# Re-planned on-chip layout of the chunk-solve buffers, with earlier loads for the first full tile and the solve's scratch moved to PSUM

A Trainium2 kernel in raw Bass, reviewed for correctness before it was run.

## The reference

~~~python
import jax, jax.numpy as jnp
from jax import lax
import numpy as np
D_MODEL = 1024
BATCH = 1
SEQ = 1024
DEPTH = 1
DEC_BATCH = 8
DEC_SEQ = 4
PAST_LEN = 8192
PAGE_SIZE = 128
N_META = 16
CONV_CH = D_MODEL // 2
SCONV_K = 3
GDN_HEADS = 4
GDN_DK = 128
GDN_DV = 128
GDN_CONV_K = 4
CHUNK = 64
FFN_HIDDEN = 4 * D_MODEL
EPS = 1e-6
QKV_W = GDN_HEADS * (2 * GDN_DK + GDN_DV)
O_B = 0
O_C = O_B + CONV_CH
O_H = O_C + CONV_CH
O_QKV = O_H + CONV_CH
O_G = O_QKV + QKV_W
O_A = O_G + GDN_HEADS * GDN_DV
O_BETA = O_A + GDN_HEADS
IN_W = O_BETA + GDN_HEADS
MIX_W = CONV_CH + GDN_HEADS * GDN_DV
kernel_name = 'hymba_shortconv_gated_deltanet_step'
def rmsnorm(x, g):
    xf = x.astype(jnp.float32)
    y = xf * lax.rsqrt(jnp.mean(xf * xf, axis=-1, keepdims=True) + EPS)
    return (y * g.astype(jnp.float32)).astype(x.dtype)
def l2norm(x):
    return x * lax.rsqrt(jnp.sum(x * x, axis=-1, keepdims=True) + EPS)
def causal_dwconv(x, buf, w):
    xp = jnp.concatenate([buf.astype(x.dtype), x], axis=1)
    y = lax.conv_general_dilated(xp, w[:, None, :].astype(x.dtype), window_strides=(1,), padding='VALID',
                                 dimension_numbers=('NWC', 'WIO', 'NWC'), feature_group_count=x.shape[-1])
    return y, xp[:, xp.shape[1] - (w.shape[0] - 1):]
def chunk_len(t):
    return CHUNK if t % CHUNK == 0 else t
def gated_delta_chunked(q, k, v, g, beta, state, chunk):
    b, t, h, _ = q.shape
    dv = v.shape[-1]
    n = t // chunk
    def blocks(a):
        a = a.reshape((b, n, chunk, h) + a.shape[3:])
        return jnp.moveaxis(jnp.moveaxis(a, 1, 0), 2, 3)
    qc, kc, vc, gc, bc = blocks(q), blocks(k), blocks(v), blocks(g), blocks(beta)
    G = jnp.cumsum(gc, axis=-1)
    idx = jnp.arange(chunk)
    causal = idx[:, None] >= idx[None, :]
    strict = idx[:, None] > idx[None, :]
    decay = jnp.exp(jnp.where(causal, G[..., :, None] - G[..., None, :], -jnp.inf))
    kb = kc * bc[..., None]
    lower = jnp.where(strict, jnp.einsum('nbhid,nbhjd->nbhij', kb, kc) * decay, 0.0)
    eye = jnp.eye(chunk, dtype=jnp.float32)
    rhs = jnp.concatenate([vc * bc[..., None], kb * jnp.exp(G)[..., None]], axis=-1)
    sol = lax.linalg.triangular_solve(eye + lower, rhs, left_side=True, lower=True)
    u, w = sol[..., :dv], sol[..., dv:]
    qk = jnp.einsum('nbhid,nbhjd->nbhij', qc, kc) * decay
    q_dec = qc * jnp.exp(G)[..., None]
    g_last = G[..., -1]
    k_dec = kc * jnp.exp(g_last[..., None] - G)[..., None]
    def step(S, xs):
        u_i, w_i, qk_i, qd_i, kd_i, gl_i = xs
        v_new = u_i - jnp.einsum('bhcd,bhde->bhce', w_i, S)
        o_i = jnp.einsum('bhcd,bhde->bhce', qd_i, S) + jnp.einsum('bhij,bhje->bhie', qk_i, v_new)
        S = S * jnp.exp(gl_i)[..., None, None] + jnp.einsum('bhcd,bhce->bhde', kd_i, v_new)
        return S, o_i
    S, o = lax.scan(step, state, (u, w, qk, q_dec, k_dec, g_last))
    o = jnp.moveaxis(jnp.moveaxis(o, 3, 2), 0, 1).reshape(b, t, h, dv)
    return o, S
def hybrid_layer(h, buf_a, buf_qkv, ssm, segments, norm_mix, w_in, conv_a_w, conv_qkv_w, a_log, dt_bias,
                 gdn_norm, w_out, norm_ffn, w_up, w_down):
    f32 = jnp.float32
    bsz, t, _ = h.shape
    xn = rmsnorm(h, norm_mix)
    z = xn @ w_in
    conv_out, new_a = causal_dwconv(z[..., O_C:O_H] * z[..., O_H:O_QKV], buf_a, conv_a_w)
    y_a = z[..., O_B:O_C] * conv_out
    qkv, new_qkv = causal_dwconv(z[..., O_QKV:O_G], buf_qkv, conv_qkv_w)
    qkv = jax.nn.silu(qkv.astype(f32))
    nq = GDN_HEADS * GDN_DK
    q = l2norm(qkv[..., :nq].reshape(bsz, t, GDN_HEADS, GDN_DK)) * (GDN_DK ** -0.5)
    k = l2norm(qkv[..., nq:2 * nq].reshape(bsz, t, GDN_HEADS, GDN_DK))
    v = qkv[..., 2 * nq:].reshape(bsz, t, GDN_HEADS, GDN_DV)
    g = -jnp.exp(a_log.astype(f32)) * jax.nn.softplus(z[..., O_A:O_BETA].astype(f32) + dt_bias.astype(f32))
    beta = jax.nn.sigmoid(z[..., O_BETA:IN_W].astype(f32))
    S = ssm.astype(f32)
    outs = []
    start = 0
    for seg in segments:
        sl = slice(start, start + seg)
        o_s, S = gated_delta_chunked(q[:, sl], k[:, sl], v[:, sl], g[:, sl], beta[:, sl], S, chunk_len(seg))
        outs.append(o_s)
        start += seg
    o = jnp.concatenate(outs, axis=1)
    gate = z[..., O_G:O_A].reshape(bsz, t, GDN_HEADS, GDN_DV).astype(f32)
    o = rmsnorm(o, gdn_norm) * jax.nn.silu(gate)
    y_b = o.reshape(bsz, t, GDN_HEADS * GDN_DV).astype(h.dtype)
    h = h + jnp.concatenate([y_a, y_b], axis=-1) @ w_out
    u = jax.nn.relu(rmsnorm(h, norm_ffn) @ w_up)
    h = h + (u * u) @ w_down
    return h, new_a, new_qkv, S.astype(ssm.dtype)
def setup_inputs(seed: int = 0) -> dict:
    key = jax.random.key(seed)
    ks = jax.random.split(key, 20)
    nrm = jax.random.normal
    f32 = jnp.float32
    x_prompt = nrm(ks[0], (BATCH, SEQ, D_MODEL), f32)
    x_sample = nrm(ks[1], (DEC_BATCH, DEC_SEQ, D_MODEL), f32)
    state_conv_a = nrm(ks[2], (DEPTH, DEC_BATCH, SCONV_K - 1, CONV_CH), f32)
    state_conv_qkv = nrm(ks[3], (DEPTH, DEC_BATCH, GDN_CONV_K - 1, QKV_W), f32)
    state_ssm = 0.3 * nrm(ks[4], (DEPTH, DEC_BATCH, GDN_HEADS, GDN_DK, GDN_DV), f32)
    meta_tokens = nrm(ks[5], (N_META, D_MODEL), f32)
    norm_mix = 1.0 + 0.02 * nrm(ks[6], (DEPTH, D_MODEL), f32)
    w_in = nrm(ks[7], (DEPTH, D_MODEL, IN_W), f32) * D_MODEL ** -0.5
    conv_a_w = nrm(ks[8], (DEPTH, SCONV_K, CONV_CH), f32) * SCONV_K ** -0.5
    conv_qkv_w = nrm(ks[9], (DEPTH, GDN_CONV_K, QKV_W), f32) * GDN_CONV_K ** -0.5
    a_log = jnp.log(jax.random.uniform(ks[10], (DEPTH, GDN_HEADS), f32, 1.0, 16.0))
    dt = jnp.exp(jax.random.uniform(ks[11], (DEPTH, GDN_HEADS), f32, np.log(1e-3), np.log(1e-1)))
    dt_bias = dt + jnp.log(-jnp.expm1(-dt))
    gdn_norm = 1.0 + 0.02 * nrm(ks[12], (DEPTH, GDN_DV), f32)
    w_out = nrm(ks[13], (DEPTH, MIX_W, D_MODEL), f32) * MIX_W ** -0.5
    norm_ffn = 1.0 + 0.02 * nrm(ks[14], (DEPTH, D_MODEL), f32)
    w_up = nrm(ks[15], (DEPTH, D_MODEL, FFN_HIDDEN), f32) * D_MODEL ** -0.5
    w_down = nrm(ks[16], (DEPTH, FFN_HIDDEN, D_MODEL), f32) * FFN_HIDDEN ** -0.5
    norm_final = 1.0 + 0.02 * nrm(ks[17], (D_MODEL,), f32)
    return {'x_prompt': x_prompt, 'x_sample': x_sample, 'state_conv_a': state_conv_a,
            'state_conv_qkv': state_conv_qkv, 'state_ssm': state_ssm, 'meta_tokens': meta_tokens,
            'norm_mix': norm_mix, 'w_in': w_in, 'conv_a_w': conv_a_w, 'conv_qkv_w': conv_qkv_w,
            'a_log': a_log, 'dt_bias': dt_bias, 'gdn_norm': gdn_norm, 'w_out': w_out,
            'norm_ffn': norm_ffn, 'w_up': w_up, 'w_down': w_down, 'norm_final': norm_final}
def reference(x_prompt, x_sample, state_conv_a, state_conv_qkv, state_ssm, meta_tokens, norm_mix, w_in,
              conv_a_w, conv_qkv_w, a_log, dt_bias, gdn_norm, w_out, norm_ffn, w_up, w_down, norm_final):
    bp, tp, _ = x_prompt.shape
    bs, ts, _ = x_sample.shape
    meta = jnp.broadcast_to(meta_tokens[None].astype(x_prompt.dtype), (bp, N_META, D_MODEL))
    hp = jnp.concatenate([meta, x_prompt], axis=1)
    hs = x_sample
    pa, pq, ps, sa, sq, ss = [], [], [], [], [], []
    for l in range(DEPTH):
        lw = (norm_mix[l], w_in[l], conv_a_w[l], conv_qkv_w[l], a_log[l], dt_bias[l], gdn_norm[l],
              w_out[l], norm_ffn[l], w_up[l], w_down[l])
        hp, a_p, q_p, s_p = hybrid_layer(
            hp, jnp.zeros((bp, SCONV_K - 1, CONV_CH), x_prompt.dtype),
            jnp.zeros((bp, GDN_CONV_K - 1, QKV_W), x_prompt.dtype),
            jnp.zeros((bp, GDN_HEADS, GDN_DK, GDN_DV), state_ssm.dtype), (N_META, tp), *lw)
        hs, a_s, q_s, s_s = hybrid_layer(hs, state_conv_a[l], state_conv_qkv[l], state_ssm[l], (ts,), *lw)
        pa.append(a_p); pq.append(q_p); ps.append(s_p)
        sa.append(a_s.astype(state_conv_a.dtype)); sq.append(q_s.astype(state_conv_qkv.dtype)); ss.append(s_s)
    y_prompt = rmsnorm(hp, norm_final)[:, N_META:]
    y_sample = rmsnorm(hs, norm_final)
    return (y_prompt, y_sample, jnp.stack(pa), jnp.stack(pq), jnp.stack(ps), jnp.stack(sa), jnp.stack(sq), jnp.stack(ss))
_drawn_inputs = setup_inputs
def setup_inputs(seed=0):
    import zlib
    import numpy as np
    out = dict(_drawn_inputs(seed))
    spreads = {}
    factors = {'gdn_norm': 8.0, 'norm_ffn': 3.591, 'norm_final': 2.87}
    for name, (base, spread) in spreads.items():
        noise = np.random.default_rng([zlib.crc32(name.encode()), seed]).standard_normal(out[name].shape)
        drawn = base * np.exp(spread * noise) if base else spread * noise
        out[name] = __import__('jax').numpy.asarray(drawn.astype(out[name].dtype))
    for name, factor in factors.items():
        out[name] = (out[name] * factor).astype(out[name].dtype)
    return out
~~~

## The kernel before

This version passed the check below.

Parts that the change does not touch are left out, as marked.

~~~python
from contextlib import ExitStack
import numpy as np
import concourse.bass as bass
from concourse import mybir
ALU = mybir.AluOpType
ACT = mybir.ActivationFunctionType
AX = mybir.AxisListType
F32 = mybir.dt.float32
F32R = mybir.dt.float32r
P = 128
D = 1024
KT = D // P
SEQ, META, NSEQ, LSEQ = 1024, 16, 8, 4
NH = 4
CONV = D // 2
QKVW = NH * 3 * P
FFN = 4 * D
EPS = 1e-6
NS = NSEQ * LSEQ
C0 = NS + META
NT = 1 + SEQ // P
TOK = C0 + SEQ
PRM = TOK - NS
GROUPS = [(0, C0 + 2 * P), (C0 + 2 * P, 3 * P), (C0 + 5 * P, 3 * P)]
GTILES = [(0, 1, 2), (3, 4, 5), (6, 7, 8)]
KEPT = NS + SEQ
KEPT_GROUPS = [(0, NS + 2 * P), (NS + 2 * P, 3 * P), (NS + 5 * P, 3 * P)]
O_B, O_C, O_H, O_QKV = 0, CONV, 2 * CONV, 3 * CONV
O_G = O_QKV + QKVW
O_A = O_G + NH * P
FAR_BELOW = -1e30
SOLVED, SOLVED_SMALL = 32, 16
LEVELS = (5, 6)
IN_TILES = ([("k", h, O_QKV + NH * P + P * h) for h in range(NH)] + [("q", h, O_QKV + P * h) for h in range(NH)]
            + [("v", h, O_QKV + 2 * NH * P + P * h) for h in range(NH)] + [("gate", h, O_G + P * h) for h in range(NH)]
            + [x for i in range(CONV // P) for x in (("C", i, O_C + P * i), ("H", i, O_H + P * i), ("B", i, O_B + P * i))])
N_IN = len(IN_TILES)
N_OUT = D // P
N_MIX = N_IN + N_OUT
FB = 4
NB = FFN // (FB * P)
HALF, PART = KEPT // 2, KEPT // 4
PAIRS = D // (2 * P)
PRODUCTS = [("A11", "B11", ((0, 0, 1), (1, 1, 1))), ("A12", "B21", ((0, 0, 1),)), ("S1", "T1", ((1, 0, -1), (1, 1, 1))),
            ("S2", "T2", ((1, 1, 1),)), ("S3", "T3", ((0, 1, -1), (1, 1, 1))), ("S4", "B22", ((0, 1, 1),)),
            ("A22", "T4", ((1, 0, 1),))]
READS = [len(x[2]) for x in PRODUCTS]
NP = len(PRODUCTS)
OPS = ("B11", "T1", "B21", "B22", "T2", "T3", "T4")
# ... lines 50 to 53 left out
def constants():
# ... lines 55 to 63 left out
    main[:16, 2 * P + 2 * C0:] = np.tile(np.eye(8), (2, 1))
# ... lines 65 to 75 left out
def build(nc, x_prompt, x_sample, state_conv_a, state_conv_qkv, state_ssm, meta_tokens, norm_mix, w_in,
# ... lines 77 to 80 left out
    with ctx:
        NY = 5
        SLOT = TOK * 4
        R1 = 16512
        RK = R1 + 16 * SLOT
        RYA = RK + 8 * SLOT
        RQ = RK + 4 * SLOT
        RG = RK + 20 * SLOT
        RING = RK + 24 * SLOT
        RZ = RING + 6 * 4096
        ZB = 4448
        RS = RZ + 2 * ZB
# ... lines 93 to 95 left out
        def small(name, shape):
# ... lines 97 to 100 left out
            at["small"] += (size + 31) // 32 * 32
            assert at["small"] <= 229368, name
            return t
        def sem(name):
            return ctx.enter_context(nc.semaphore(name))
        ps_pair = [ctx.enter_context(nc.psum_tensor(f"banks{i}", [P, 2, 512], F32)) for i in range(4)]
# ... lines 107 to 119 left out
        OPB = 2 * (FB // 2) * HALF * 4
# ... lines 121 to 138 left out
        sq_l = [place(f"squares_low{i}", [P, TOK], F32R, RYA + (4 + i) * SLOT) for i in range(2)]
        NROW = 3 * NH
        pick = place("pick", [P, 2 * NROW], F32R, RYA + 6 * SLOT)
        ssr = place("ss_rows", [NROW, 3 * P], F32, RYA + 7 * SLOT)
        cm = small("c_main", [P, 2 * P + 2 * C0 + 2 * NH])
        eye, upper = cm[:, 0:P], cm[:, P:2 * P]
        upper_s, same_s = cm[0:C0, 2 * P:2 * P + C0], cm[0:C0, 2 * P + C0:2 * P + 2 * C0]
        fold_ab = cm[0:16, 2 * P + 2 * C0:]
        one = small("one", [P, 1])
        mhalf = small("minus_half", [P, 1])
        tq = small("tq", [P, QKVW // P, 28])
        ta = small("ta", [P, CONV // P, 19])
        tn = small("tn", [P, 16])
        gn = small("gdn_norm_col", [P, 1])
        al = small("a_log_b", [P, NH])
        dtb = small("dt_bias_b", [P, NH])
        last_in = [small(f"last_in{i}", [P, 27]) for i in range(2)]
        last_out = [small(f"last_out{i}", [27, P]) for i in range(2)]
        ssx = small("ssx", [P, NT])
        rx = small("rx", [P, NT])
        ab = small("ab", [P, NT, 2 * NH])
        sc = {n: small(n, [P, NT, NH]) for n in
              ("g", "beta", "gneg", "eg", "egl", "eglb", "nk", "rk", "c", "p", "kd_s", "rq_s", "sso", "fo", "tmp")}
        g_seq = small("g_seq", [P, NSEQ, NH])
        eg_seq = small("eg_seq", [P, NSEQ, NH])
        HB = NH * P * 4
        HC = NH * C0 * 4
        FREE = 1152
        At = place("At", [P, NH * P], F32, FREE)
        X = place("X", [P, NH * P], F32, FREE + HB)
        qk = place("qk", [P, NH * P], F32, FREE + 3 * HB)
        Y = [place(f"Y{i}", [P, NH * P], F32, FREE + (4 + i) * HB) for i in range(2)]
        kg = place("kg", [P, NH * P], F32, FREE + 2 * HB)
        kd = place("kd", [P, NH * P], F32, FREE + 6 * HB)
        cg = place("c_levels", [P, P], F32, FREE + 7 * HB)
        ahead_big = place("ahead_big", [P, P], F32, FREE + 7 * HB + 512)
        assert FREE + 7 * HB + 1024 <= R1
        lev = {k: cg[:, P // 2 * i:P // 2 * (i + 1)] for i, k in enumerate(LEVELS)}
        SB = SOLVED * SOLVED
        blocks = place("blocks", [P, SB], F32, FREE)
        inverse = place("inverse", [P, SB], F32, FREE + 3 * HB)
        outer = place("outer", [P, SB // 4], F32, FREE + 5 * HB)
        NB0 = NH * C0 // SOLVED_SMALL
        SB0 = SOLVED_SMALL * SOLVED_SMALL
        blocks0 = place("blocks0", [NB0, SB0], F32, FREE + 6 * HB)
        inverse0 = place("inverse0", [NB0, SB0], F32, FREE + 6 * HB + 4 * SB0)
        outer0 = place("outer0", [NB0, SB0 // 4], F32, FREE + 2 * HB)
        Dm = [place(f"decay{i}", [P, NH * P], F32, RG + i * HB) for i in range(2)]
        At_s = [place(f"At_spilled{i}", [P, NH * P], F32, RG + (2 + i) * HB) for i in range(2)]
        gate = [place(f"gate_row{i}", [P, TOK], F32, RG + i * SLOT) for i in range(2)]
        vn = place("vn", [P, NH * P], F32, RG + 2 * SLOT)
        wn = place("wn", [P, NH * P], F32, RG + 2 * SLOT + HB)
        pb = {k: place(f"pairs{k}", [P, NH * P], F32, RG + 2 * SLOT + (2 + i) * HB) for i, k in enumerate(LEVELS)}
        ahead_small = place("ahead_small", [P, C0], F32, RG + 2 * SLOT + 4 * HB)
        assert 4 * HB + 4 * C0 <= 2 * SLOT
        qk0 = place("qk0", [C0, NH * C0], F32, RG + 2 * SLOT + HB)
        RV = RK + 16 * SLOT
        vnew = place("v_new", [P, NH * P], F32, RV)
        ob = place("o_tok", [P, NH * P], F32, RV + HB)
        t1 = place("qs_scaled", [P, NH * P], F32, RV + 2 * HB)
        ybt = place("yb_full", [P, NH, P], F32, RV + 3 * HB)
        S = place("S", [P, NH * P], F32, RV + 4 * HB)
        vt = place("v_tile", [P, NH, P], F32, RV + 5 * HB)
        gt = [place(f"gate_tile{i}", [P, NH, P], F32, RV + (6 + i) * HB) for i in range(2)]
        assert 8 * HB <= 4 * SLOT
        SSs = [place(f"S_sample{i}", [P, 2, NSEQ, P], F32, RYA + (2 + 4 * i) * SLOT) for i in range(2)]
        vm = [place(f"v_masked{i}", [C0, NSEQ, P], F32, RYA + (1 + 4 * i) * SLOT) for i in range(2)]
        wsT = place("ws_feat", [P, NH, C0], F32, RYA)
        qsT = place("qs_feat", [P, NH, C0], F32, RYA + HC)
        wq = place("wq_sample", [P, NH, NSEQ, 2 * LSEQ], F32, RYA + 2 * HC)
        Y0 = place("Y_t0", [C0, NH * C0], F32, RYA + 2 * HC + 1024)
        assert 3 * HC + 1024 <= SLOT
        kd0 = place("kd_t0", [C0, NH * P], F32, RYA + 4 * SLOT)
        v_meta = place("v_meta", [C0, NH * P], F32, RYA + 4 * SLOT + HB)
        def scratch(name, shape):
            return nc.dram_tensor(name, shape, F32, kind="Internal").ap()
        BP = SOLVED * P + SOLVED
        BP0 = SOLVED_SMALL * C0 + SOLVED_SMALL
        At_d, X_d, Y_d = [scratch(n, [(NT - 1) * NH * P // SOLVED, BP]) for n in ("At_kept", "X_kept", "Y_kept")]
        At0_d, Y0_d = [scratch(n, [NB0, BP0]) for n in ("At0_kept", "Y0_kept")]
        D_d = scratch("decay_kept", [NT - 1, P, NH * P])
        v_d = scratch("v_kept_rows", [NH, P, TOK])
        gate_d = scratch("gate_kept_rows", [NH, P, TOK])
        xs = place("x_slice", [P, NT, P], F32, RZ)
        xs0 = place("x_slice0", [P, NT, P], F32, FREE)
        hsq = place("h_squares", [P, TOK], F32, RZ + NT * P * 4)
        ROW = KEPT * 4
        u_row = [place(f"u_row{i}", [P, KEPT], F32, a) for i, a in enumerate(
            [RK + NP * OPB, RK + NP * OPB + ROW, FREE, FREE + ROW, FREE + 2 * ROW, RZ])]
        assert NP * OPB + 2 * ROW <= 16 * SLOT and ROW <= NT * P * 4
        s_tmp = [place(f"w_sum{i}", [P, FB // 2, P], F32, FREE + 3 * ROW + 1024 * i) for i in range(2)]
        assert FREE + 3 * ROW + 2048 <= R1
        u_h = place("u_last_high", [P, FB, KEPT], F32R, R1)
        u_l = place("u_last_low", [P, FB, KEPT], F32R, R1 + FB * ROW)
        wx_h = [place(f"w_last_high{i}", [P, FB, 2 * P], F32R, R1 + 2 * FB * ROW + 8192 * i) for i in range(PAIRS)]
        wx_l = [place(f"w_last_low{i}", [P, FB, 2 * P], F32R, R1 + 2 * FB * ROW + 8192 * i + 4096) for i in range(PAIRS)]
        assert 2 * FB * ROW + 8192 * PAIRS <= 16 * SLOT
        nfin = place("norm_final_b", [P, D], F32, RK)
        yt = [place(f"y_tok{i}", [P, D], F32, RK + 4096 * (1 + i)) for i in range(NY)]
        assert 4096 * (1 + NY) <= NP * OPB
        LAST_GROUPS = (1, 2, 0)
        FIN = [t for g in LAST_GROUPS for t in GTILES[g]]
        def fin_bank(r):
            return 0 if r == NT - 1 else 4 + 2 * (r % 2)
        O_BANK, S_BANK, L_BANK, M_BANK = 4, 5, 6, 7
        s_norm = sem("s_norm"); s_row = sem("s_row"); s_xin = [sem(f"s_xin{i}") for i in range(5)]; s_const = sem("s_const")
        x_sq = sem("x_sq"); x_pow = sem("x_pow"); x_ms = sem("x_ms"); x_scaled = sem("x_scaled")
        x_turned = sem("x_turned"); x_high = sem("x_high"); x_low = sem("x_low")
        set_ones = sem("set_ones"); rows_turned = sem("rows_turned"); rows_kept = sem("rows_kept")
        ab_hi = sem("ab_hi"); ab_lo = sem("ab_lo"); ab_made = sem("ab_made"); ab_kept = sem("ab_kept")
        ab_turned = sem("ab_turned"); ab_tok = sem("ab_tok"); ab_act = sem("ab_act"); g_ready = sem("g_ready")
        g_summed = sem("g_summed"); g_kept = sem("g_kept"); g_exp = sem("g_exp")
        w_load = [sem("w_load0"), sem("w_load1")]
# ... lines 252 to 264 left out
        gathered = sem("gathered"); gathered0 = sem("gathered0"); inverse_set = sem("inverse_set")
        solved = sem("solved"); solved_turned = sem("solved_turned"); solved0 = sem("solved0")
        pb_zero = sem("pb_zero"); zeroed = sem("zeroed")
        x_sent = sem("x_sent"); y_sent = sem("y_sent"); y0_sent = sem("y0_sent"); y0_load = sem("y0_load")
        v_sent = sem("v_sent"); gate_sent = [sem("gate_sent0"), sem("gate_sent1")]
        at_load = sem("at_load"); x_load = sem("x_load"); y_load = [sem("y_load0"), sem("y_load1")]
# ... lines 271 to 280 left out
        ss_decayed = sem("ss_decayed"); vm_made = sem("vm_made"); ss_made = sem("ss_made"); ss_kept = sem("ss_kept")
        x_slice = [sem("x_slice0"), sem("x_slice1")]; x_slice_t = sem("x_slice_t"); x_slice_kept = sem("x_slice_kept")
        hg_high_s = sem("hg_high_s"); hg_low_s = sem("hg_low_s"); h_sq = sem("h_sq")
        h_sum = sem("h_sum"); rstd_b = sem("rstd_b"); rstd_mid = sem("rstd_mid")
# ... lines 285 to 299 left out
        def dve_reads_to(n):
            return 3 * (sum(not a for a in act_reads[:n]) + max(0, n - N_IN))
        def has_last(n):
            return IN_TILES[n][0] in ("k", "q", "v", "H")
        N_LAST = sum(has_last(n) for n in range(N_IN))
        PER_UP, PER_DOWN = 3 * FB, NP * PAIRS
# ... lines 306 to 330 left out
        UNIT_BANKS, UNIT_READ = unit_tables()
# ... lines 332 to 346 left out
        def splits_before(n):
# ... lines 348 to 350 left out
            whole, part = (k - FB) // (FB + PAIRS), (k - FB) % (FB + PAIRS)
            extra = whole * PAIRS + max(0, part - FB)
            return n + (NP - 1) * min(extra, (NB - 1) * PAIRS)
        def up_half(b, i):
# ... lines 355 to 367 left out
        HALF_FREE = half_releases()
        def up_half_free(b, i):
            return max(HALF_FREE[up_half(b, i) - 2, j] for j in range(4))
        def set_free(b, s):
            return HALF_FREE[set_half(b, s) - 2, s % 4]
# ... lines 373 to 383 left out
        OPS_PER_BLOCK = NP * (FB // 2)
        def op_count(b, j, name):
            return OPS_PER_BLOCK * b + NP * j + OPS.index(name) + 1
        T_ORDER = ("T1", "T2", "T3", "T4")
# ... lines 388 to 402 left out
        SQUARE_AFTER = {2: 3, 4: 4, 5: 5, 7: 6, 8: 7, 9: 8}
        SCALE_AFTER = {5: 3, 6: 4, 7: 5, 9: 6, 10: 7, 11: 8}
        TURN_AHEAD = 5
# ... lines 406 to 422 left out
        def kept_tile(d, t):
            n = NH * P // SOLVED
            return d[n * (t - 1):n * t, :].rearrange("(h b) f -> h (b f)", h=NH)[:, 0:P * P]\
                .rearrange("h (j i) -> j h i", i=P)
        def kept_tile0(d):
            return d.rearrange("(h b) f -> h (b f)", h=NH)[:, 0:C0 * C0].rearrange("h (j i) -> j h i", i=C0)
        def kept_blocks(d, size, width):
            return d[:, 0:size * width].rearrange("n (i c) -> n i c", c=width)[:, :, 0:size]
        ROWS_AT = 18
        KK_AT = ROWS_AT + 1
        SMALL_SOLVE = (28, 29)
        SOLVE = {30: 3, 31: 3, 32: 3, 33: 3, 34: 3, 35: 3, 36: 5, 37: 5, 38: 3}
        TILE0 = {"k": 30, "w": 35, "sample": (36, 37), "v": 39, "use": 40, "next": 41, "states": 42, "turn": 46, "gate": 50}
        FIRST_ROUND, NEXT_ROUND, STEPS = 42, 47, 5
        LAST_PREPARED = NEXT_ROUND + STEPS * (NT - 2) - 1
        LAST_LAST = 12
        TURN_H = {57: 17, 67: 20, 77: 23, 82: 26}
# ... lines 440 to 455 left out
        def _(sp):
# ... lines 457 to 484 left out
            def slice_x(f):
# ... lines 486 to 489 left out
                else:
                    sp.wait_ge(x_slice_t, 3 * f)
                cols, dst = slice(P * f, P * f + P), xs if f else xs0
                sp.dma_start(dst[0:NS, 0, :], xs_v[:, cols]).then_inc(x_slice[f % 2], 16)
                sp.dma_start(dst[:, 1:NT, :], xp_v[:, :, cols]).then_inc(x_slice[f % 2], 16)
# ... lines 495 to 502 left out
            def gather(t):
                sp.wait_ge(at_sent[t % 2], 16 * (t // 2 + 1))
                if t == 0:
                    sp.dma_start(blocks0[:, :].rearrange("n (j i) -> n j i", i=SOLVED_SMALL),
                                 kept_blocks(At0_d, SOLVED_SMALL, C0)).then_inc(gathered0, 16)
                else:
                    n = NH * P // SOLVED
                    r = slice(n * (t - 1), n * t)
                    sp.dma_start(blocks[r, :].rearrange("n (j i) -> n j i", i=SOLVED),
                                 kept_blocks(At_d[r, :], SOLVED, P)).then_inc(gathered, 16)
            def step(u):
                n, g = u // 3, u % 3
                if g == 0 and n == 1:
                    sp.dma_start(cg[:, :], c_gdn[:, 0:P]).then_inc(s_levels, 16)
                    sp.dma_start(ahead_big[:, :], c_gdn[:, P:2 * P]).then_inc(s_ahead, 16)
                    sp.dma_start(ahead_small[:, :], c_gdn[:, 2 * P:2 * P + C0]).then_inc(s_ahead, 16)
                    sp.wait_ge(pb_zero, 2)
                    sp.dma_start(kept_tile0(Y0_d), h3(pb[6][0:C0, 0:NH * C0])).then_inc(zeroed, 16)
                if g == 1 and 2 <= n < NT + 1:
                    sp.dma_start(kept_tile(X_d, n - 1), h3(pb[6][:, :])).then_inc(zeroed, 16)
                    sp.dma_start(kept_tile(Y_d, n - 1), h3(pb[6][:, :])).then_inc(zeroed, 16)
                if KK_AT <= u < KK_AT + NT:
                    t = u - KK_AT
                    if t:
                        spill_decay(t)
                    spill_at(t)
                    if t:
                        gather(t - 1)
                if u == KK_AT + NT:
                    gather(NT - 1)
                if u == SMALL_SOLVE[-1]:
                    sp.wait_ge(solved0, 1)
                    sp.wait_ge(zeroed, 16 * (2 * NT - 1))
                    sp.dma_start(kept_blocks(Y0_d, SOLVED_SMALL, C0),
                                 blocks0[:, :].rearrange("n (j i) -> n j i", i=SOLVED_SMALL)).then_inc(y0_sent, 16)
                if u == TILE0["k"]:
                    sp.wait_ge(norms_mid, 2)
                    for h in range(NH):
                        sp.dma_start(SSs[h // 2][:, h % 2, :, :], ssm_v[:, h, :, :]).then_inc(s_states, 16)
                    sp.wait_ge(y0_sent, 16)
                    sp.dma_start(h3(Y0[:, :]), kept_tile0(Y0_d)).then_inc(y0_load, 16)
                if g == 2 and n >= 9 and IN_TILES[n - 1][0] == "v":
                    h = IN_TILES[n - 1][1]
                    sp.wait_ge(silu_done, n)
                    sp.dma_start(v_d[h], vf[:, h, :]).then_inc(v_sent, 16)
                if g == 2 and n >= 1 and n - 1 < LAST_LAST and has_last(n - 1):
                    send_last(n - 1)
                if g == 2 and IN_TILES[n][0] == "gate":
                    h = IN_TILES[n][1]
                    sp.wait_ge(acc_read_act, 3 * n + 3)
                    sp.dma_start(gate_d[h], gate[h % 2][:, :]).then_inc(gate_sent[h % 2], 16)
                if u == max(SOLVE):
                    sp.wait_ge(solved, 1)
                    sp.wait_ge(zeroed, 16 * (2 * NT - 1))
                    sp.dma_start(kept_blocks(X_d, SOLVED, P),
                                 inverse[:, :].rearrange("n (j i) -> n j i", i=SOLVED)).then_inc(x_sent, 16)
                    sp.wait_ge(solved_turned, 1)
                    sp.wait_ge(zeroed, 16 * (2 * NT - 1))
                    sp.dma_start(kept_blocks(Y_d, SOLVED, P),
                                 blocks[:, :].rearrange("n (j i) -> n j i", i=SOLVED)).then_inc(y_sent, 16)
                if TILE0["states"] <= u < TILE0["states"] + NH:
                    h = u - TILE0["states"]
                    sp.wait_ge(ss_kept, 2 * (h + 1))
                    sp.dma_start(ssm_out_v[:, h, :, :], SSs[h // 2][:, h % 2, :, :]).then_inc(out_sent, 16)
                if u == LAST_PREPARED:
                    slice_x(0)
                if u - 1 in TURN_H:
                    send_last(TURN_H[u - 1])
            for n in range(N_IN + 3):
                load(n)
                if n == 0:
                    sp.dma_start(x_big[:, 2:5, :], xp_v[:, 2:5, :]).then_inc(s_xin[3], 16)
                    sp.dma_start(x_big[:, 5:8, :], xp_v[:, 5:8, :]).then_inc(s_xin[4], 16)
                if n >= 3:
                    for u in range(3 * (n - 3), 3 * (n - 3) + 3):
                        step(u)
            for n in range(N_IN + 3, N_MIX):
                if n == N_IN + 4:
                    sp.wait_ge(s_kept, NT)
                    sp.dma_start(new_ssm_prompt.rearrange("l b h d e -> d (l b h) e"), h3(S[:, :])).then_inc(s_out, 16)
                if n > N_IN + 3:
                    slice_x(n - N_IN - 3)
                load(n)
            for f in range(N_MIX - N_IN - 3, N_OUT):
                slice_x(f)
            def load_item(n, b, i, down):
                sp.wait_ge(w_low, splits_before(n - 1))
                if down:
# ... lines 591 to 619 left out
        def _(pool):
# ... lines 621 to 680 left out
            def identities():
                pool.memset(inverse[:, :], 0.0).then_inc(inverse_set, 1)
                pool.memset(inverse0[:, :], 0.0).then_inc(inverse_set, 1)
                pool.wait_ge(inverse_set, 2)
                pool.memset(inverse[:, 0:SB:SOLVED + 1], 1.0).then_inc(inverse_set, 1)
                pool.memset(inverse0[:, 0:SB0:SOLVED_SMALL + 1], 1.0).then_inc(inverse_set, 1)
            def power(t):
# ... lines 688 to 705 left out
            for n in range(N_IN):
# ... lines 707 to 720 left out
                for u in range(3 * n, 3 * n + 3):
# ... lines 722 to 724 left out
                    if u == TILE0["sample"][-1]:
                        decay_states(0)
                        decay_states(1)
                    if u == TILE0["use"]:
                        decay_states(2)
                        decay_states(3)
# ... lines 731 to 795 left out
        def _(act):
# ... lines 797 to 896 left out
                        for b in range(2):
                            act.wait_ge(d_sent[b], 16 * (NT // 2))
                            act.wait_ge(at_sent[b], 16 * (NT // 2 + 1 - b))
                    if i >= 2 and g == 0:
                        act.wait_ge(gate_sent[i % 2], 16 * (i // 2))
                    act.wait_ge(acc_done, 3 * n + g + 1)
                    act.activation(gate[i % 2][:, c0:c0 + w], bank[:, 0:w], ACT.Silu).then_inc(acc_read_act, 1)
                if kind == "C":
                    if i == 0:
                        act.wait_ge(conv_done, 3 * NH)
                        act.wait_ge(last_cols, 3 * NH)
                    else:
                        act.wait_ge(acc_read_dve, dve_reads_to(n))
                    act.wait_ge(acc_done, 3 * n + g + 1)
                    act.activation(z[0][:, c0:c0 + w], bank[:, 0:w], ACT.Copy).then_inc(acc_read_act, 1)
            def conv_high(n, g):
                i = IN_TILES[n][1]
                c0, w = KEPT_GROUPS[g]
                if i == 2 and g == 0:
                    act.wait_ge(out_sent, 16 * NH)
                act.wait_ge(acc_read_dve, dve_reads_to(n) + g + 1)
                act.activation(ya_h[:, i, c0:c0 + w], z[1][:, c0:c0 + w], ACT.Copy).then_inc(ya_high_s, 1)
            def decay_exp(t):
                c, d = rows(t), Dm[t % 2] if t else qk0
                act.wait_ge(g_diff, t + 1)
                act.activation(heads(d, c), heads(d, c), ACT.Exp).then_inc(d_exp, 1)
            def load_solved(t):
                if t == 1:
                    act.wait_ge(x_sent, 16)
                    act.wait_ge(y_sent, 16)
                act.wait_ge(at_sent[t % 2], 16 * (t // 2 + 1))
                act.dma_start(h3(At[:, :]), kept_tile(At_d, t)).then_inc(at_load, 16)
                act.dma_start(h3(X[:, :]), kept_tile(X_d, t)).then_inc(x_load, 16)
            def load_turned(t):
                act.dma_start(h3(Y[t % 2][:, :]), kept_tile(Y_d, t)).then_inc(y_load[t % 2], 16)
            def load_decay(t):
                act.wait_ge(d_sent[t % 2], 16 * ((t + 1) // 2))
                act.dma_start(qk[:, :], D_d[t - 1]).then_inc(d_load, 16)
            def load_v(t):
                o, c = tile_cols(t)
                if t == 1:
                    act.wait_ge(v_sent, 16 * NH)
                    act.wait_ge(v_turned, 1)
                act.dma_start(vt[:, :, :], v_d[:, :, o:o + c].rearrange("h p c -> p h c")).then_inc(v_load, 16)
            def load_gate(t):
                o, c = tile_cols(t)
                if t == 0:
                    act.wait_ge(v_sent, 16 * NH)
                    act.wait_ge(v_turned, 1)
                    for b in range(2):
                        act.wait_ge(gate_sent[b], 32)
                act.dma_start(gt[t % 2][:, :, 0:c], gate_d[:, :, o:o + c].rearrange("h p c -> p h c"))\
                   .then_inc(gate_load[t % 2], 16)
            def keep_v_scaled(t):
                c = rows(t)
                act.wait_ge(v_turned, t + 1)
                if t:
                    act.wait_ge(v_made, t)
                for h in range(NH):
                    hs = slice(P * h, P * h + P)
                    ins = act.activation(vn[0:c, hs], ps[M_BANK if t else O_BANK][0:c, hs], ACT.Copy,
                                         scale=sc["nk"][0:c, t, h:h + 1])
                ins.then_inc(vn_kept, 1)
            def keep_w(t):
                act.wait_ge(w_made, t + 1)
                if t == 0:
                    act.wait_ge(q_beside, 1)
                    made = ps[O_BANK][:, 0:NH * C0].rearrange("p (h i) -> p h i", h=NH)[:, :, 0:NS]
                    act.activation(wq[:, :, :, 0:LSEQ], made.rearrange("p h (b r) -> p h b r", r=LSEQ), ACT.Copy,
                                   scale=-1.0).then_inc(w_kept, 1)
                else:
                    act.wait_ge(v_made, t)
                    act.activation(wn[:, :], ps[L_BANK][:, :], ACT.Copy, scale=-1.0).then_inc(w_kept, 1)
            def o_square(t):
                c = rows(t)
                act.wait_ge(o_kept, t + 1)
                for h in range(NH):
                    ins = act.activation(t1[0:c, P * h:P * h + P], ob[0:c, P * h:P * h + P], ACT.Square,
                                         scale=sc["rq_s"][0:c, t, h:h + 1], accum_out=sc["sso"][0:c, t, h:h + 1])
                ins.then_inc(o_sq, 1)
            def yb_high(t):
                c0, c = kept_cols(t)
                act.wait_ge(yb_full_s, t + 1)
                act.activation(yb_h[:, :, c0:c0 + c], ybt[:, :, 0:c], ACT.Copy).then_inc(yb_high_s, 1)
            def tile0_step(u):
                if u == TILE0["w"]:
                    keep_w(0)
                if u == TILE0["v"]:
                    act.wait_ge(norms_done, 2)
                    keep_v_scaled(0)
                if u == TILE0["next"]:
                    o_square(0)
                    load_solved(1)
                    load_turned(1)
                    load_decay(1)
                    load_v(1)
                if u == TILE0["gate"]:
                    yb_high(0)
                    load_gate(2)
            def round_part(t, s):
                a = t - 1
                if s == 2:
                    if a:
                        o_square(a)
                    if 2 <= t < NT:
                        load_decay(t)
                    if t + 1 < NT:
                        load_turned(t + 1)
                if s == 4 and a:
                    yb_high(a)
                    if a + 2 < NT:
                        load_gate(a + 2)
                if s == 5 and t < NT:
                    keep_w(t)
                    keep_v_scaled(t)
                    if t + 1 < NT:
                        load_solved(t + 1)
                        load_v(t + 1)
            for n in range(N_IN):
                kind, i, _ = IN_TILES[n]
                if 0 < n:
                    split_high(n + 1)
                for g in range(3):
                    u = 3 * n + g
# ... lines 1021 to 1118 left out
        def _(pe):
# ... lines 1120 to 1249 left out
            def make_w(t, bank, turned):
                c = rows(t)
                for h in range(NH):
                    ins = pe.matmul(ps[bank][:, c * h:c * h + c], kg[0:c, P * h:P * h + P],
                                    turned[0:c, c * h:c * h + c], start=True, stop=True)
                ins.then_inc(w_made, 1)
            def level_p(t, k):
# ... lines 1257 to 1266 left out
                for h in range(NH):
                    hs = slice(P * h, P * h + P)
                    ins = pe.matmul(ps[L_BANK][:, hs], At[:, hs], X[:, hs], start=True, stop=True)
                ins.then_inc(p_made, 1)
            def level_xy(t, k):
# ... lines 1272 to 1302 left out
            def next_state(t):
# ... lines 1304 to 1309 left out
                for h in range(NH):
                    hs = slice(P * h, P * h + P)
                    ins = pe.matmul(ps[O_BANK][:, hs], qk[:, hs], vnew[:, hs], start=True, stop=True)
                ins.then_inc(os_made, 1)
            def turn_o(t):
# ... lines 1315 to 1378 left out
            def tile0_step(u):
# ... lines 1380 to 1389 left out
                if u == TILE0["v"]:
                    turn_v0()
                if u == TILE0["use"]:
                    use_state0()
                if u == TILE0["next"]:
# ... lines 1395 to 1463 left out
            def turn_slice(f, g):
# ... lines 1465 to 1473 left out
                for t in GTILES[g]:
                    o, c = kept_cols(t)
                    o -= KEPT_GROUPS[g][0]
                    ins = pe.transpose(ps[6 + m % 2][:, o:o + c],
                                       (xs if f else xs0)[0:c, t, :], eye[0:c, 0:c])
                ins.then_inc(x_slice_t, 1)
            def bank_free(f, g):
# ... lines 1481 to 1601 left out
        def _(dve):
# ... lines 1603 to 1656 left out
            def ab_first():
# ... lines 1658 to 1663 left out
                link(dve.tensor_scalar(sc["eg"][:, :, :], sc["g"][:, :, :], -1.0, None, ALU.mult))
                dve.tensor_tensor(sc["eg"][:, :, :], sc["eg"][:, :, :], sc["g"][:, :, :], ALU.max).then_inc(ab_tok, 1)
            def ab_second():
                dve.wait_ge(ab_act, 4)
                link(dve.tensor_scalar(sc["g"][:, :, :], sc["g"][:, :, :], 0.0, None, ALU.max))
                link(dve.tensor_tensor(sc["g"][:, :, :], sc["g"][:, :, :], sc["tmp"][:, :, :], ALU.add))
                link(dve.tensor_tensor(sc["g"][:, :, :], sc["g"][:, :, :], al[:, :].unsqueeze(1).to_broadcast([P, NT, NH]), ALU.mult))
# ... lines 1671 to 1820 left out
            def small_solve(part):
# ... lines 1822 to 1827 left out
                if part:
                    turn_blocks(blocks0, inverse0, SOLVED_SMALL).then_inc(solved0, 1)
            def solve(u):
                j0 = sum(c for v, c in SOLVE.items() if v < u)
                if j0 == 0:
                    dve.wait_ge(gathered, 16 * (NT - 1))
                for j in range(j0, j0 + SOLVE[u]):
                    ins = solve_step(blocks, inverse, outer, SOLVED, j)
                    if j < SOLVED - 2:
                        link(ins)
                if j == SOLVED - 2:
                    ins.then_inc(solved, 1)
                    dve.wait_ge(solved, 1)
                    turn_blocks(blocks, inverse, SOLVED).then_inc(solved_turned, 1)
            def keep_k(t, bank, decayed):
                c = rows(t)
# ... lines 1844 to 1847 left out
                if t > 1:
                    dve.wait_ge(os_made, t)
                dve.tensor_tensor(h3(kg[0:c, :]), h3(b0), per_head(sc["eg"][0:c, t, :], c, P), ALU.mult)
                dve.tensor_tensor(h3(decayed[0:c, :]), h3(b0), per_head(sc["kd_s"][0:c, t, :], c, P), ALU.mult).then_inc(k_kept, 1)
            def keep_qk(t):
                dve.wait_ge(qk_made, t + 1)
                if t:
                    dve.wait_ge(d_load, 16 * t)
                d, bank = (qk, M_BANK) if t else (qk0, S_BANK)
                scaled_product(d, ps[bank], rk, d, rows(t), t).then_inc(qk_kept, 1)
            def keep_p(t, k):
                m, b = len(LEVELS) * (t - 1) + LEVELS.index(k), 2 ** k
                dve.wait_ge(p_made, m + 1)
                if t == 1:
                    dve.wait_ge(s_levels, 16)
                    dve.wait_ge(zeroed, 16 * (2 * NT - 1))
                src = ps[L_BANK][:, :].rearrange("p (h n two b) -> p h n two b", h=NH, two=2, b=b)[:, :, :, 0, :]
                dst = pb[k][:, :].rearrange("p (h n two b) -> p h n two b", h=NH, two=2, b=b)[:, :, :, 0, :]
# ... lines 1866 to 1945 left out
            def tile0_step(u):
# ... lines 1947 to 1949 left out
                if u == TILE0["sample"][-1]:
# ... lines 1951 to 1953 left out
                    for i, dst in enumerate((wsT, qsT)):
                        dve.tensor_copy(dst[:, :, 0:NS].rearrange("p h (b r) -> p h b r", r=LSEQ),
                                        both[:, :, :, LSEQ * i:LSEQ * i + LSEQ]).then_inc(ws_kept, 1)
                if u == TILE0["use"]:
                    keep_v(0)
                    dve.wait_ge(v_kept, 1)
# ... lines 1960 to 2007 left out
            for n in range(N_IN):
                kind, i, _ = IN_TILES[n]
                for g in range(3):
# ... lines 2011 to 2051 left out
                    if u % 3 == 0 and 1 <= n <= 3 * NH:
                        conv_tap(n - 1, 1)
                        conv_tap(n - 1, 2)
                    if u in SOLVE:
                        solve(u)
                    if g == 2 and 1 <= n <= LAST_LAST:
# ... lines 2058 to 2093 left out
            def up_rows(b, i, m):
# ... lines 2095 to 2099 left out
                dve.wait_ge(acc_read_dve, read(u))
                dve.scalar_tensor_tensor(out=row, in0=row, scalar=0.0, in1=row, op0=ALU.max, op1=ALU.mult).then_inc(u_full, 1)
            def op_low(b, j, name):
                dve.wait_ge(u_high_s, op_count(b, j, name))
# ... lines 2104 to 2123 left out
            LOWS_AT = [("B11", "T1"), ("B21", "B22"), ("T2",), ("T3", "T4")]
# ... lines 2125 to 2178 left out
_INS = ["x_prompt", "x_sample", "state_conv_a", "state_conv_qkv", "state_ssm", "meta_tokens", "norm_mix", "w_in",
        "conv_a_w", "conv_qkv_w", "a_log", "dt_bias", "gdn_norm", "w_out", "norm_ffn", "w_up", "w_down", "norm_final"]
_OUTS = [(1, SEQ, D), (NSEQ, LSEQ, D), (1, 1, 2, CONV), (1, 1, 3, QKVW), (1, 1, NH, P, P),
         (1, NSEQ, 2, CONV), (1, NSEQ, 3, QKVW), (1, NSEQ, NH, P, P)]
def kernel(**inputs):
# ... lines 2184 to 2188 left out
    for name in _INS + list(tables):
        a = np.ascontiguousarray(tables[name] if name in tables else inputs[name])
        arrays[f"in_{name}"] = a
        args.append(nc.dram_tensor(f"in_{name}", a.shape, mybir.dt.from_np(a.dtype), kind="ExternalInput").ap())
    for i, shape in enumerate(_OUTS):
        args.append(nc.dram_tensor(f"out_{i}", shape, F32, kind="ExternalOutput").ap())
# ... lines 2195 to 2198 left out
~~~

## The change

The change lets the loads for tile 1 start before the block inversion has been fully stored, so the first round no longer waits for all of it. `Y` moves over `blocks`, `At` and `qk` move to space the big solve does not use, and the solve's `outer` scratch moves into PSUM bank 7. The stores of `X_d` and `Y_d` go ahead of the other work in their SP step. On ACT, `load_solved(1)`, `load_decay(1)` and `load_turned(1)` are issued at unit 40 instead of 41, each behind only the semaphore it is meant to need.

~~~diff
--- before.py
+++ after.py
@@ -163,22 +163,22 @@
         eg_seq = small("eg_seq", [P, NSEQ, NH])
         HB = NH * P * 4
         HC = NH * C0 * 4
         FREE = 1152
-        At = place("At", [P, NH * P], F32, FREE)
-        X = place("X", [P, NH * P], F32, FREE + HB)
-        qk = place("qk", [P, NH * P], F32, FREE + 3 * HB)
-        Y = [place(f"Y{i}", [P, NH * P], F32, FREE + (4 + i) * HB) for i in range(2)]
-        kg = place("kg", [P, NH * P], F32, FREE + 2 * HB)
+        Y = [place(f"Y{i}", [P, NH * P], F32, FREE + (1 - i) * HB) for i in range(2)]
+        At = place("At", [P, NH * P], F32, FREE + 2 * HB)
+        X = place("X", [P, NH * P], F32, FREE + 3 * HB)
+        kg = place("kg", [P, NH * P], F32, FREE + 4 * HB)
+        qk = place("qk", [P, NH * P], F32, FREE + 5 * HB)
         kd = place("kd", [P, NH * P], F32, FREE + 6 * HB)
         cg = place("c_levels", [P, P], F32, FREE + 7 * HB)
         ahead_big = place("ahead_big", [P, P], F32, FREE + 7 * HB + 512)
         assert FREE + 7 * HB + 1024 <= R1
         lev = {k: cg[:, P // 2 * i:P // 2 * (i + 1)] for i, k in enumerate(LEVELS)}
         SB = SOLVED * SOLVED
         blocks = place("blocks", [P, SB], F32, FREE)
         inverse = place("inverse", [P, SB], F32, FREE + 3 * HB)
-        outer = place("outer", [P, SB // 4], F32, FREE + 5 * HB)
+        outer = ps[7][:, 0:SB // 4]
         NB0 = NH * C0 // SOLVED_SMALL
         SB0 = SOLVED_SMALL * SOLVED_SMALL
         blocks0 = place("blocks0", [NB0, SB0], F32, FREE + 6 * HB)
         inverse0 = place("inverse0", [NB0, SB0], F32, FREE + 6 * HB + 4 * SB0)
@@ -219,9 +219,10 @@
         D_d = scratch("decay_kept", [NT - 1, P, NH * P])
         v_d = scratch("v_kept_rows", [NH, P, TOK])
         gate_d = scratch("gate_kept_rows", [NH, P, TOK])
         xs = place("x_slice", [P, NT, P], F32, RZ)
-        xs0 = place("x_slice0", [P, NT, P], F32, FREE)
+        xs0 = place("x_slice0", [P, NT, P], F32, FREE + 2 * HB)
+        assert NT * P * 4 <= 3 * HB
         hsq = place("h_squares", [P, TOK], F32, RZ + NT * P * 4)
         ROW = KEPT * 4
         u_row = [place(f"u_row{i}", [P, KEPT], F32, a) for i, a in enumerate(
             [RK + NP * OPB, RK + NP * OPB + ROW, FREE, FREE + ROW, FREE + 2 * ROW, RZ])]
@@ -529,8 +530,16 @@
                     if t:
                         gather(t - 1)
                 if u == KK_AT + NT:
                     gather(NT - 1)
+                if u == max(SOLVE):
+                    sp.wait_ge(solved, 1)
+                    sp.wait_ge(zeroed, 16 * (2 * NT - 1))
+                    sp.dma_start(kept_blocks(X_d, SOLVED, P),
+                                 inverse[:, :].rearrange("n (j i) -> n j i", i=SOLVED)).then_inc(x_sent, 16)
+                    sp.wait_ge(solved_turned, 1)
+                    sp.dma_start(kept_blocks(Y_d, SOLVED, P),
+                                 blocks[:, :].rearrange("n (j i) -> n j i", i=SOLVED)).then_inc(y_sent, 16)
                 if u == SMALL_SOLVE[-1]:
                     sp.wait_ge(solved0, 1)
                     sp.wait_ge(zeroed, 16 * (2 * NT - 1))
                     sp.dma_start(kept_blocks(Y0_d, SOLVED_SMALL, C0),
@@ -550,17 +559,8 @@
                 if g == 2 and IN_TILES[n][0] == "gate":
                     h = IN_TILES[n][1]
                     sp.wait_ge(acc_read_act, 3 * n + 3)
                     sp.dma_start(gate_d[h], gate[h % 2][:, :]).then_inc(gate_sent[h % 2], 16)
-                if u == max(SOLVE):
-                    sp.wait_ge(solved, 1)
-                    sp.wait_ge(zeroed, 16 * (2 * NT - 1))
-                    sp.dma_start(kept_blocks(X_d, SOLVED, P),
-                                 inverse[:, :].rearrange("n (j i) -> n j i", i=SOLVED)).then_inc(x_sent, 16)
-                    sp.wait_ge(solved_turned, 1)
-                    sp.wait_ge(zeroed, 16 * (2 * NT - 1))
-                    sp.dma_start(kept_blocks(Y_d, SOLVED, P),
-                                 blocks[:, :].rearrange("n (j i) -> n j i", i=SOLVED)).then_inc(y_sent, 16)
                 if TILE0["states"] <= u < TILE0["states"] + NH:
                     h = u - TILE0["states"]
                     sp.wait_ge(ss_kept, 2 * (h + 1))
                     sp.dma_start(ssm_out_v[:, h, :, :], SSs[h // 2][:, h % 2, :, :]).then_inc(out_sent, 16)
@@ -921,14 +921,17 @@
                 act.wait_ge(g_diff, t + 1)
                 act.activation(heads(d, c), heads(d, c), ACT.Exp).then_inc(d_exp, 1)
             def load_solved(t):
                 if t == 1:
-                    act.wait_ge(x_sent, 16)
-                    act.wait_ge(y_sent, 16)
+                    act.wait_ge(solved0, 1)
                 act.wait_ge(at_sent[t % 2], 16 * (t // 2 + 1))
                 act.dma_start(h3(At[:, :]), kept_tile(At_d, t)).then_inc(at_load, 16)
+                if t == 1:
+                    act.wait_ge(x_sent, 16)
                 act.dma_start(h3(X[:, :]), kept_tile(X_d, t)).then_inc(x_load, 16)
             def load_turned(t):
+                if t <= 2:
+                    act.wait_ge(y_sent, 16)
                 act.dma_start(h3(Y[t % 2][:, :]), kept_tile(Y_d, t)).then_inc(y_load[t % 2], 16)
             def load_decay(t):
                 act.wait_ge(d_sent[t % 2], 16 * ((t + 1) // 2))
                 act.dma_start(qk[:, :], D_d[t - 1]).then_inc(d_load, 16)
@@ -983,14 +986,15 @@
                     keep_w(0)
                 if u == TILE0["v"]:
                     act.wait_ge(norms_done, 2)
                     keep_v_scaled(0)
+                if u == TILE0["use"]:
+                    load_solved(1)
+                    load_decay(1)
+                    load_turned(1)
+                    load_v(1)
                 if u == TILE0["next"]:
                     o_square(0)
-                    load_solved(1)
-                    load_turned(1)
-                    load_decay(1)
-                    load_v(1)
                 if u == TILE0["gate"]:
                     yb_high(0)
                     load_gate(2)
             def round_part(t, s):
~~~

## The check

The check is the build for the chip, then a run in the instruction-level simulator with its race detector on. The run must end, and the outputs must be finite and agree with the reference within bounds. The ways it can end:

A. it passes
B. a data race: two accesses to the same memory (SBUF, PSUM or DRAM) that nothing orders, a PSUM bank conflict among them
C. a semaphore race: a wait that different increments can meet, or an increment or clear that is not ordered with a wait and can change what the wait sees
D. deadlock or hang: instructions wait on each other for ever, whether the build finds the cycle, the simulator stops, or the run times out
E. NaN or inf turns up in an output or on the way
F. wrong values: finite, but they differ from the reference by more than the check allows
G. a read of memory that was never written or still holds another tile's data, or an access out of bounds
H. the build refuses the kernel: no space, an operand or instruction that the hardware rules do not allow, or a check of the builder such as low-precision accumulation
I. the chip stops the program with an error

## The review, before the run

**Layout, in units of HB = 2048 bytes from FREE.**
- Before: At 0, X 1, kg 2, qk 3, Y0 4, Y1 5, kd 6. `blocks` is 4096 bytes at 0–2, `inverse` is 4096 bytes at 3–5, and `outer` starts at 5. Slot 2 (kg) lay outside the big solve.
- After: Y1 0, Y0 1, At 2, X 3, kg 4, qk 5, kd 6. `blocks` stays at 0–2 and `inverse` stays at 3–5. So `inverse` now covers X **and kg**.

**kg against inverse (least trusted).** kg is not used only from round 1.
- `keep_k` writes `kg[0:c, :]` for every t, tile 0 included. Only the decayed copy has a tile-0 buffer of its own, `kd0`.
- `make_w` likewise reads `kg[0:c, P * h:P * h + P]` for every t.
- `TILE0` puts k at unit 30 and w at 35. `SOLVE` runs over units 30–38, with 3·6+5+5+3 = 31 steps. kg(0) is therefore live in the middle of the solve.

kg(0) covers partitions 0–47 and floats 512–1023 of `inverse`, which are rows 16–31 of the blocks of tiles 1–3. The elimination keeps updating rows below its pivot, so rows 16–31 are rewritten in nearly every step.

PE reads kg for `make_w(0)` after `k_kept`. The solve writes on DVE at units 31–36 are tied to that read by no shown wait. DVE does not wait on `w_made` between steps, and PE does not wait on `solved`. This is an unordered PE read against DVE writes. Even if the order happened to be fixed, `keep_k(0)` would destroy the identity, so values would be wrong.

**X load against turn_blocks.** `solved` is incremented before `turn_blocks(blocks, inverse, SOLVED)` reads `inverse`. ACT loads X over the first half of `inverse` behind `act.wait_ge(x_sent, 16)` alone. `x_sent` follows `solved`, not `solved_turned`. The old code waited for `y_sent` too and came after `o_square(0)`. This is a second likely race, unless omitted code at units 38–40 orders it.

**kg(1) against the X store.** `keep_k(1)` now also overwrites `inverse` while SP's store to `X_d` may still read it. `keep_k` shows no wait on `x_sent`. Omitted PE ordering could cover this.

**outer in bank 7.**
- Capacity is 256 fp32 of 512, which is enough for 16·16.
- The Trainium skill's PSUM page allows one PSUM tensor input per VectorE instruction. Product into `outer`, then subtract, should respect that.
- Tile 0 uses O_BANK for v and w and S_BANK for qk, so M_BANK looks free. `UNIT_BANKS` and the last-column transposes are not shown. A PE write there would also be a bank conflict.
- Later use is safe: PE's tile-0 state work needs DVE's `v_kept`, which comes after the solve.

**Checked and found safe.**
- At load: it covers `outer0`, and `act.wait_ge(solved0, 1)` closes that.
- Y loads: Y1 and Y0 lie on `blocks`, and `if t <= 2: act.wait_ge(y_sent, 16)` covers both.
- qk load: slot 5 is no longer used by the solve.
- `xs0`: 4608 bytes at slots 2–4.25 cover At, X and a quarter of kg, the same tensors as before.
- `zeroed`: 1 + 2·8 = 17 increments of 16 match `16 * (2 * NT - 1)`. The dropped second wait was redundant.
- Deadlock: in step 38 the SP waits on DVE's solve, which needs nothing later from SP. The v store still precedes the gate wait. ACT at unit 40 has already passed `v_turned`, so `v_sent` can complete.
- Build: `eye[0:c, 0:c]` shows that a slice can be sliced again, so `outer` as an AP is acceptable.

The values involved are finite, so corruption would give wrong numbers rather than NaN. The race detector should object before any comparison.

A 6%, B 80%, C 1%, D 2%, E 2%, F 7%, G 1%, H 1%, I 0%

Forecast: B.

## The result

The version read memory that it had not written, or went out of bounds.

~~~text
RuntimeError: Attempt to read data for sbuf tensor inverse_145 (id: 102) accessed memory that's potentially conflicting with
  - kg_139 (line 95, 
~~~

## The repair

A later version passed the same check. Against the failing version:

~~~diff
--- before.py
+++ after.py
@@ -158,23 +158,23 @@
         rx = small("rx", [P, NT])
         ab = small("ab", [P, NT, 2 * NH])
         sc = {n: small(n, [P, NT, NH]) for n in
               ("g", "beta", "gneg", "eg", "egl", "eglb", "nk", "rk", "c", "p", "kd_s", "rq_s", "sso", "fo", "tmp")}
         g_seq = small("g_seq", [P, NSEQ, NH])
         eg_seq = small("eg_seq", [P, NSEQ, NH])
         HB = NH * P * 4
         HC = NH * C0 * 4
         FREE = 1152
-        Y = [place(f"Y{i}", [P, NH * P], F32, FREE + (1 - i) * HB) for i in range(2)]
-        At = place("At", [P, NH * P], F32, FREE + 2 * HB)
+        qk = place("qk", [P, NH * P], F32, FREE)
+        Y = [place(f"Y{i}", [P, NH * P], F32, FREE + (1 + 3 * i) * HB) for i in range(2)]
+        kg = place("kg", [P, NH * P], F32, FREE + 2 * HB)
         X = place("X", [P, NH * P], F32, FREE + 3 * HB)
-        kg = place("kg", [P, NH * P], F32, FREE + 4 * HB)
-        qk = place("qk", [P, NH * P], F32, FREE + 5 * HB)
+        At = place("At", [P, NH * P], F32, FREE + 5 * HB)
         kd = place("kd", [P, NH * P], F32, FREE + 6 * HB)
         cg = place("c_levels", [P, P], F32, FREE + 7 * HB)
         ahead_big = place("ahead_big", [P, P], F32, FREE + 7 * HB + 512)
         assert FREE + 7 * HB + 1024 <= R1
         lev = {k: cg[:, P // 2 * i:P // 2 * (i + 1)] for i, k in enumerate(LEVELS)}
         SB = SOLVED * SOLVED
         blocks = place("blocks", [P, SB], F32, FREE)
         inverse = place("inverse", [P, SB], F32, FREE + 3 * HB)
         outer = ps[7][:, 0:SB // 4]
@@ -921,18 +921,19 @@
                 act.wait_ge(g_diff, t + 1)
                 act.activation(heads(d, c), heads(d, c), ACT.Exp).then_inc(d_exp, 1)
             def load_solved(t):
                 if t == 1:
                     act.wait_ge(solved0, 1)
                 act.wait_ge(at_sent[t % 2], 16 * (t // 2 + 1))
                 act.dma_start(h3(At[:, :]), kept_tile(At_d, t)).then_inc(at_load, 16)
                 if t == 1:
                     act.wait_ge(x_sent, 16)
+                    act.wait_ge(solved_turned, 1)
                 act.dma_start(h3(X[:, :]), kept_tile(X_d, t)).then_inc(x_load, 16)
             def load_turned(t):
                 if t <= 2:
                     act.wait_ge(y_sent, 16)
                 act.dma_start(h3(Y[t % 2][:, :]), kept_tile(Y_d, t)).then_inc(y_load[t % 2], 16)
             def load_decay(t):
                 act.wait_ge(d_sent[t % 2], 16 * ((t + 1) // 2))
                 act.dma_start(qk[:, :], D_d[t - 1]).then_inc(d_load, 16)
             def load_v(t):
@@ -983,20 +984,20 @@
                 act.activation(yb_h[:, :, c0:c0 + c], ybt[:, :, 0:c], ACT.Copy).then_inc(yb_high_s, 1)
             def tile0_step(u):
                 if u == TILE0["w"]:
                     keep_w(0)
                 if u == TILE0["v"]:
                     act.wait_ge(norms_done, 2)
                     keep_v_scaled(0)
                 if u == TILE0["use"]:
                     load_solved(1)
+                    load_turned(1)
                     load_decay(1)
-                    load_turned(1)
                     load_v(1)
                 if u == TILE0["next"]:
                     o_square(0)
                 if u == TILE0["gate"]:
                     yb_high(0)
                     load_gate(2)
             def round_part(t, s):
                 a = t - 1
                 if s == 2:
~~~

## Which parts matter

Each of these was run through the same check:

- only the part of the repair at lines 167 to 171 (from `Y = [place(f"Y{i}", [P, NH * P], F32, FREE + (1 - i) * HB) for i in ra`) of the failing version: failed with a data race ("RaceCondition: Single-core race (core 0) / WRITE(X_139) without proper synchronization with prior op READ(inverse_145) which is DVE instruction #349, but this WRITE is only synchronized with DVE instructions through #348. The current op is SDMA packets on HWDGE queue of Activation (qActDynamicHW) engines 0,1,2,3,4,5,6,7,8,9,10,11,12,13,14,15 (#12 on engine 0). / Prior Instruction I-13961 : DVE TensorCopy wait:S[solved]>=1 out=[dt.float32@blocks_144_set:[[1024, 128], [1, 1024]]] in=[dt.float32@inverse_145_set:[[1024, 128], [1, 32], [32, 32]]]  update:S[so")
- only the part of the repair at lines 930 to 930 (from `act.dma_start(h3(X[:, :]), kept_tile(X_d, t)).then_inc(x_load, 16)`) of the failing version: read memory that it had not written, or went out of bounds, as before
- only the part of the repair at lines 992 to 993 (from `load_decay(1)`) of the failing version: read memory that it had not written, or went out of bounds, as before
- the repair without its part at lines 167 to 171 (from `Y = [place(f"Y{i}", [P, NH * P], F32, FREE + (1 - i) * HB) for i in ra`) of the failing version: read memory that it had not written, or went out of bounds, as before
- the repair without its part at lines 930 to 930 (from `act.dma_start(h3(X[:, :]), kept_tile(X_d, t)).then_inc(x_load, 16)`) of the failing version: failed with a data race ("RaceCondition: Single-core race (core 0) / WRITE(X_139) without proper synchronization with prior op READ(inverse_145) which is DVE instruction #349, but this WRITE is only synchronized with DVE instructions through #348. The current op is SDMA packets on HWDGE queue of Activation (qActDynamicHW) engines 0,1,2,3,4,5,6,7,8,9,10,11,12,13,14,15 (#12 on engine 0). / Prior Instruction I-13961 : DVE TensorCopy wait:S[solved]>=1 out=[dt.float32@blocks_144_set:[[1024, 128], [1, 1024]]] in=[dt.float32@inverse_145_set:[[1024, 128], [1, 32], [32, 32]]]  update:S[so")
- the repair without its part at lines 992 to 993 (from `load_decay(1)`) of the failing version: failed with a data race ("RaceCondition: Single-core race (core 0) / WRITE(qk_135) without proper synchronization with prior op READ(blocks_144) that updates y_sent to 16, but this WRITE only waited on y_sent >= 0. Both are SDMA packets (numbered per (queue, engine) ring, over the whole run, in the order their producers registered them): prior is packets on HWDGE queue of SP (qSPDynamicHW) engines 0,1,2,3,4,5,6,7,8,9,10,11,12,13,14,15 (#100 on engine 0); current is packets on HWDGE queue of Activation (qActDynamicHW) engines 0,1,2,3,4,5,6,7,8,9,10,11,12,13,14,15 (#13 on engine 0)")

## Why

**The overlap.** The change placed `kg` at `FREE + 4 * HB` and left `inverse`, of `SB` = 1024 floats or 4096 bytes, at `FREE + 3 * HB`. With `HB` = 2048, `inverse` covers slots 3 and 4, so `kg` lies on its second half. Before the change `kg` was at slot 2, outside both `blocks` (slots 0 and 1) and `inverse`.

**Why they are live together.** `keep_k` writes `kg[0:c, :]` for every tile; only its `decayed` output can be redirected, and `kd0` exists for that. `make_w` reads `kg[0:c, P * h:P * h + P]` for every tile too. Tile 0 therefore uses `kg`. `TILE0` puts "k" at unit 30 and "w" at 35, while `SOLVE` covers units 30 to 38.

For tile 0, c = `C0` = 48. The write covers partitions 0–47 and floats 512–1023 of `inverse`, which are rows 16–31 of the 32 × 32 blocks of tiles 1 to 3.

**How the message arises.** `keep_k` and `solve` are both issued by DVE, so the `kg` write and the next solve work follow each other in one queue. A later read of `inverse` meets bytes last written as `kg`. That is the report: a read of `inverse_145` "potentially conflicting with" `kg_139`. The printed message breaks off there. It does not name the reading instruction, and further conflicts may have been listed. The body of `solve_step` is left out, so a solve step is the likely reader but is not shown.

**What removes it.** The layout part (lines 167 to 171) puts `kg` back at slot 2. Run alone, it removes this report. The repair without it fails as before. This is a cure, because the two tensors no longer share bytes.

**A second fault, hidden behind the first.** For tile 1 the change let the X load go once `x_sent` had come, with no wait for `y_sent` or `solved_turned`. `x_sent` follows `solved`, but `turn_blocks(blocks, inverse, SOLVED)` reads `inverse` after `solved`, and `X` lies on the first half of `inverse`.

The layout alone, and the repair without the wait, both fail with WRITE(X_139) against READ(inverse_145), the TensorCopy from `inverse` to `blocks`. The added `act.wait_ge(solved_turned, 1)` orders them, since that increment is on `turn_blocks`. The old code had no such pair: there `X` was at slot 1, off `inverse`, and it waited for `y_sent` before either load. `X` was already at slot 3 in the failing version, so the gap was there too. The wait has nothing to do with the first report: alone, it leaves that report in place.

**The swap of `load_turned(1)` and `load_decay(1)`.** The new layout makes it necessary; it mends nothing in the failing version. There `qk` was at slot 5, free of the big solve once `outer` had gone to PSUM. The repair puts `qk` at slot 0, on `blocks`. `load_turned(1)` waits for `y_sent`, so issuing it first protects the `qk` load. Without the swap the tool reports WRITE(qk_135) against READ(blocks_144).

**Not at fault.** `outer` in bank 7, the earlier SP stores and the move to unit 40 all remain in the version that passed.

**Not settled.** No run shows whether PE's read of `kg` against the solve's writes, or `keep_k(1)` against the store of `inverse`, would also have been reported. A repair that only moves `kg` and adds the wait, keeping `qk` clear of `blocks`, is not run. With `At` now at slot 5, the kept `solved0` wait may no longer be needed; not run.

## On a chip

Yes, by the code: `kg` lies on the second half of `inverse`, so tile 0's keys would replace part of `inverse` and give wrong numbers for tiles 1 to 3 and, through the state they pass on, for the tiles after them, with nothing in the code shown to report it. Solve steps that write those rows before PE reads `kg` would spoil tile 0 as well. The hidden X load could also overwrite `inverse` while DVE reads it; the Trainium skill's "Trainium Architecture — The Big Picture" page calls unsynchronised concurrent access to the same memory a real hazard. No chip run is shown.

## The review in hindsight

The review named the cause and chose another letter. "So `inverse` now covers X **and kg**", together with the remark that `keep_k` writes `kg` for every tile, is the fault, and the partition and row arithmetic is right.

The step that went wrong is the one from "This is an unordered PE read against DVE writes", which may be true and which no run settles, to "The race detector should object before any comparison". It took the cross-engine pair as the first to be met. But `keep_k` and `solve` are both DVE code, so a solve step that follows the `kg` write in that queue can meet the foreign bytes whatever PE does. By the tables, "k" is at unit 30 and the solve goes on at 31, while PE's "w" comes only at 35. A read of `inverse` bytes owned by `kg` is thus likely the earlier event; the calls of `keep_k` and `make_w` for tile 0 are left out.

The review saw this ordered case ("Even if the order happened to be fixed") but carried it only to wrong values, and gave G 1%.

Its second suspicion, that "`x_sent` follows `solved`, not `solved_turned`", was right. Two partial runs report exactly that race.

## What to carry to other kernels

When buffers are re-planned over one another, list every use of each moved tensor, tile 0 and other special trips included, and compare its lifetime with that of everything now under it. When a combined wait is split, check what else the dropped semaphore covered: `y_sent` also covered the read of `inverse` by `turn_blocks`. Once an overlap is found, find the first access that meets foreign bytes; a read of bytes that another tensor now owns can be reported as a bad read before any race is. Sitting on one engine does not make the pair safe: on VectorE a read after a write still needs a wait or an explicit drain.
